# A change to a kernel

A Trainium2 kernel in raw Bass. Each change is traced through the code before it is run; then its result is given, and at the end why.

## The inputs

From the reference program:

~~~python
D_MODEL = 1024
BATCH = 1
SEQ = 256
DEPTH = 1
D_MIX = D_MODEL
D_POOL = D_MIX // 2
D_ATTN = D_MIX - D_POOL
POOL_WINDOWS = (2, 4, 8, 16)
N_POOL_GROUPS = len(POOL_WINDOWS)
POOL_GROUP_DIM = D_POOL // N_POOL_GROUPS
HEAD_DIM = 64
N_HEADS = D_ATTN // HEAD_DIM
DILATION_PAIRS = ((128, 1), (512, 4), (2048, 16))
Q_BLOCK = 128
D_PROJ_IN = D_POOL + 3 * D_ATTN
D_FF = 2816
N_MOD = 9
EPS = 1e-6
DEPTH_2 = 2
N_MIXERS = 2
N_HEADS_2 = D_MODEL // HEAD_DIM
MIX_WIDTH = N_HEADS_2 * HEAD_DIM
N_KV_A = max(1, N_HEADS_2 // 8)
N_KV_B = max(1, N_HEADS_2 // 4)
WINDOW = 128
MOBA_BLOCK = 256
MOBA_TOPK = 3
MOBA_Q_CHUNK = 16
ROPE_THETA = 10000.0
NORM_EPS = 1e-5
NEG = -1e30
N_LAYERS_A = (DEPTH_2 + 1) // 2
N_LAYERS_B = DEPTH_2 // 2
IN_A = 2 * MIX_WIDTH + 2 * N_KV_A * HEAD_DIM
IN_B = 2 * MIX_WIDTH + 2 * N_KV_B * HEAD_DIM
_drawn_inputs = setup_inputs
def setup_inputs(seed=0):
    out = dict(first_inputs(seed))
    for name, value in second_inputs(seed + 1).items():
        if name != "x":
            out[name + "_2"] = value
    return out
def setup_inputs(seed=0):
    import zlib
    import numpy as np
    out = dict(_drawn_inputs(seed))
    spreads = {}
    factors = {'b_ada': 2.69,
     'g_ffn1': 7.367,
     'g_mix': 4.872,
     'pool_scale': 5.284,
     'g_ffn2': 7.279,
     'norm_g_2': 8.0,
     'sinks_a_2': 5.317,
     'final_g_2': 2.943}
    for name, (base, spread) in spreads.items():
        noise = np.random.default_rng([zlib.crc32(name.encode()), seed]).standard_normal(out[name].shape)
        drawn = base * np.exp(spread * noise) if base else spread * noise
        out[name] = jnp.asarray(drawn.astype(out[name].dtype))
    for name, factor in factors.items():
        out[name] = (out[name] * factor).astype(out[name].dtype)
    return out
~~~

## The kernel

This version passes the check below. Parts that the changes do not touch are left out, as marked.

~~~python
from contextlib import ExitStack
import numpy as np
import concourse.bass as bass
from concourse import mybir
F32 = mybir.dt.float32
F32R = mybir.dt.float32r
ALU = mybir.AluOpType
ACT = mybir.ActivationFunctionType
AX_X = mybir.AxisListType.X
P = 128
S = 256
D = 1024
DC = D // P
F = 2816
UC = 256
UNIT = DC * UC
FB = F // UC
# ... lines 18 to 21 left out
SCALE = HD ** -0.5
MOD_UNITS = 9 * D // UC
MOD_START = 2 * D // UC
# ... lines 25 to 52 left out
def mixer_plan():
    u, p, r, h, g, y, z = 3 * FB, 0, 0, 0, 0, 0, 0
    mods = MOD_START
    plans = {}
    for name in ("pool", "window", "causal"):
# ... lines 58 to 66 stand in the diff
            for i in range(1, 4):
                order += [f"Q{i}", f"TPV{i - 1}", "ROTQ", f"Z{i}", f"SC{i}"]
            order += ["OUTA", "TPV3", "OUTB", "OUT1", "OUT2", "OUT3"]
        for what in order:
            kind, i = what.rstrip("0123456789"), what.lstrip("ABCDEFGHIJKLMNOPQRSTUVWXYZ")
            i = int(i) if i else 0
            st = dict(kind=kind, i=i, mixer=name)
            if kind in ("U", "K", "V", "KV", "Q", "Z", "W"):
                st.update(job=True, p=p, first=p == first_job)
# ... lines 76 to 86 left out
            elif kind in ("ROTK", "ROTQ"):
                st.update(r=r, p=p - 1 if kind == "ROTQ" else first_job)
                r += 1
            elif kind == "SC":
                st.update(h=h, local=h - first_head, rots=r, mods=mods, q=q)
                h += 4
            elif kind == "MOD":
                st["h"] = h
                mods = i + 2
            elif kind == "TPV":
                st.update(h=first_head + 4 * i, g=g, y=y, local=4 * i)
                g += 2
                y += 2
            elif kind in ("OUTA", "OUTB", "OUT"):
                st["u"] = u
                st["first_y"] = first_y
                if kind != "OUTA":
# ... lines 104 to 107 left out
        for st, after in zip(steps, steps[1:]):
            st["next"] = after
        if name == "pool":
            u += 3 * FB
        plans[name] = steps
# ... lines 113 to 128 stand in the diff
def build(nc, x, c, w_ada, b_ada, g_ffn1, w1_gate, w1_up, w1_down, g_mix, w_in, w_pool, pool_scale, w_out,
          g_ffn2, w2_gate, w2_up, w2_down, g_final, norm_g_2, w_in_a_2, sinks_a_2, w_in_b_2, w_out_2,
          final_g_2, shape_consts, out):
    with ExitStack() as ctx:
        def sb(name, shape, dt=F32):
            return ctx.enter_context(nc.sbuf_tensor(name, shape, dt))
        def sem(name):
            return ctx.enter_context(nc.semaphore(name))
# ... lines 137 to 139 left out
        ada = sb("ada", [P, 2, DC, UC])
        macc = sb("macc", [P, 2, UC])
# ... lines 142 to 148 left out
        xo = sb("xo", [P, 2, D])
# ... lines 150 to 170 left out
        cpad = sb("cpad", [P, DC, 32])
# ... lines 172 to 185 left out
        acc = [ctx.enter_context(nc.psum_tensor(f"acc{i}", [P, 512], F32)) for i in range(4)]
        sc = [ctx.enter_context(nc.psum_tensor(f"sc{i}", [P, 512], F32)) for i in range(2)]
        tp0 = ctx.enter_context(nc.psum_tensor("tp0", [P, 512], F32))
        stat = ctx.enter_context(nc.psum_tensor("stat", [P, 512], F32))
        tp = [tp0, acc[2]]
# ... lines 191 to 198 stand in the diff
        rowsB = kd[0:60, 1, 0:P]
        ident = consts[:, C_IDENT:C_IDENT + P]
        rotation = consts[:, C_ROT:C_ROT + P]
        cos2 = consts[:, C_COS:C_COS + S].unsqueeze(1).to_broadcast([P, 2, S])
        sin2 = consts[:, C_SIN:C_SIN + S].unsqueeze(1).to_broadcast([P, 2, S])
        cos1, sin1 = consts[:, C_COS:C_COS + S], consts[:, C_SIN:C_SIN + S]
        silu_g = tmp[:, 0:2, 0:S]
        hidden = tmp[:, 2:4, 0:S]
# ... lines 207 to 212 stand in the diff
        lo_done = sem("lo_done")
        ffn_used = sem("ffn_used")
        consts_in = sem("consts_in")
        wpool_in = sem("wpool_in")
        tables_in = sem("tables_in")
        late_in = sem("late_in")
        rows_in = sem("rows_in")
# ... lines 220 to 233 stand in the diff
        res_done = sem("res_done")
        sq_done = sem("sq_done")
        sqs_done = sem("sqs_done")
# ... lines 237 to 281 left out
        w_ada_v = by_chunk(w_ada[0])
# ... lines 283 to 293 left out
        def head_place(mixer, local):
            kv = {"pool": local // 2, "window": local // 8, "causal": local // 4}[mixer]
            v = {"pool": local, "window": local // 8, "causal": local // 4}[mixer]
            return local % 2, kv, HD * v
        @block.sync
        def _(sp):
            def load_unit(u, view, add=0, reps=None):
                if u >= NS or reps is not None:
                    sp.wait_ge(lo_done, u - NS + 1 + (3 * reps if reps is not None else 0))
                sp.dma_start(raw[:, u % NS, :].rearrange("p (c n) -> p c n", c=view.shape[1]),
# ... lines 304 to 312 stand in the diff
            sp.dma_start(rowsB[0:8, :], g_ffn1.rearrange("a (k p) -> (a k) p", p=P)).then_inc(rows_in, 16)
            sp.dma_start(rowsA, b_ada.rearrange("a (k p) -> (a k) p", p=P)).then_inc(rows_in, 16)
            for n, a in enumerate(START_ORDER):
                if n == 7:
                    load_unit(0, ffn_w[0][0][:, :, 0:UC])
                if n >= 4:
                    sp.wait_ge(row_done, n - 3)
                sp.dma_start(start_slots[n % 4], w_ada_v[:, :, a * UC:(a + 1) * UC]).then_inc(ada0_in[n % 4], 16)
            sp.wait_ge(row_done, 5)
            load_unit(1, ffn_w[0][1][:, :, 0:UC])
            for f in range(2):
                base = FFN_UNIT[f]
                gate, up, down = ffn_w[f]
                if f == 1:
                    load_unit(base, gate[:, :, 0:UC])
                    load_unit(base + 1, up[:, :, 0:UC])
                    load_ada(32)
                    load_ada(33)
                first = f == 0
                if first:
                    sp.wait_ge(row_done, 6)
                    load_unit(2, gate[:, :, UC:2 * UC])
                    load_unit(3, up[:, :, UC:2 * UC])
                    sp.wait_ge(row_done, MOD_START)
                    load_ada(8)
                    load_ada(9)
                    load_unit(4, down[:, 0:2, :])
                for start, end in ((1, 4), (4, FB - 1)) if first else ((0, 4), (4, FB - 1)):
                    with sp.Fori(start, end) as j:
                        u = base + 2
                        load_unit(u, gate[:, :, bass.ds(j * UC + UC, UC)], reps=j)
                        load_unit(u + 1, up[:, :, bass.ds(j * UC + UC, UC)], reps=j)
                        load_unit(u + 2, down[:, bass.ds(j * 2, 2), :], reps=j)
                        if first:
# ... lines 347 to 360 stand in the diff
                            continue
                        n = st["i"] if st["kind"] != "OUTB" else 0
                        if st["kind"] in ("OUTB", "OUT"):
                            load_unit(st["u"], out_w[name][:, :, n * UC:(n + 1) * UC])
                        else:
                            at = first_col[name][st["kind"]] + n * UC
                            load_unit(st["u"], in_w[name][:, :, at:at + UC])
                        for a in ada_after.get(st["u"], ()):
                            load_ada(a)
                if first:
                    sp.dma_start(fgain[:, :], final_g_2.rearrange("(a n) -> a n", a=1).to_broadcast([P, D])
                                 ).then_inc(late_in, 16)
                    sp.dma_start(sinks[:, :], sinks_a_2.to_broadcast([P, 16])).then_inc(late_in, 16)
            for j in range(4):
                sp.wait_ge(res_out, j + 1)
                sp.dma_start(out[0].rearrange("(b p) n -> p b n", p=P)[:, :, j * UC:(j + 1) * UC],
                             xo[:, :, j * UC:(j + 1) * UC]).then_inc(out_sent, 16)
            sp.wait_ge(out_sent, 64)
        @block.gpsimd
        def _(pool):
# ... lines 381 to 385 left out
            def product(a, reps=None):
                to = ada[:, ADA_SLOT[a]]
                pool.wait_ge(ada_in[ADA_SLOT[a]], ada_landings(a) + (16 * reps if reps is not None else 0))
                nc.gpsimd.tensor_tensor(to, to, c_mul, ALU.mult).then_inc(prod_done, 1)
            def add_squares(k):
                for m in range(1, 4):
# ... lines 392 to 395 left out
                    nc.gpsimd.tensor_tensor(std[:, :], first, sq[:, m], ALU.add).then_inc(sqs_done, 1)
            nc.gpsimd.memset(ones[:, :], 1.0).then_inc(set_done, 1)
            nc.gpsimd.memset(pw[:, :, :], 0.0).then_inc(set_done, 1)
            nc.gpsimd.memset(cpad[:, :, :], 0.0).then_inc(set_done, 1)
            pool.wait_ge(c_done, 1)
            product(8)
            product(9)
            with pool.Fori(0, FB - 1) as j:
                product(10, reps=j)
            def bias(h):
# ... lines 406 to 409 left out
                nc.gpsimd.tensor_tensor(alibi[:, h % 2], alibi[:, h % 2], consts[:, C_MULT:C_MULT + SW],
                                        ALU.add).then_inc(alibi_done, 1)
            def pooling(g):
                src = tmp[:, g]
                own = tmp[:, g, 8:8 + S]
                for i in range(g + 1):
                    to = pw[:, i % 2]
                    link(nc.gpsimd.tensor_tensor(to[:, 8:8 + S], src[:, 8:8 + S], src[:, 8 - 2 ** i:8 - 2 ** i + S],
                                                 ALU.add))
                    src = to
                win = src[:, 8:8 + S]
                link(nc.gpsimd.tensor_scalar(win, win, 1.0 / 2 ** (g + 1), None, ALU.mult))
                link(nc.gpsimd.tensor_tensor(win[:, 0:16], win[:, 0:16],
                                             consts[:, C_COUNT + 16 * g:C_COUNT + 16 * (g + 1)], ALU.mult))
# ... lines 424 to 430 stand in the diff
            bias(1)
            pool.wait_ge(hlo_done, FB)
            link(nc.gpsimd.memset(tmp[:, :, 0:8], 0.0))
            for st in PLANS["pool"]:
                if st["kind"] == "U":
                    pool.wait_ge(job_out, st["p"] + 1)
                    pooling(2 * st["i"])
                    pooling(2 * st["i"] + 1)
# ... lines 439 to 446 stand in the diff
            for k in range(3, 6):
                add_squares(k)
        @block.scalar
        def _(act):
            def high(u, reps=None, by=None):
# ... lines 452 to 454 left out
                act.wait_ge(landed[u % NS], n + 16 * reps if reps is not None else n)
                nc.scalar.activation(whi[:, u % NS], raw[:, u % NS], ACT.Copy).then_inc(hi_done, 1)
# ... lines 457 to 467 left out
            def deviation(k):
                act.wait_ge(ss_done, DC + 5 * k)
                eps = tiny[:, 0:1] if k <= 3 else tiny[:, 1:2]
                nc.scalar.activation(std[:, :], ss_ps, ACT.Sqrt, bias=eps, scale=1.0 / D).then_inc(std_done, 1)
            def norm_high(k, chunks=range(DC)):
                for m in chunks:
# ... lines 474 to 485 stand in the diff
                pair = bank[:, :].rearrange("p (b n) -> p b n", b=2)
                kind, i, mixer = st["kind"], st["i"], st["mixer"]
                if kind == "U":
                    ins = nc.scalar.activation(tmp[:, 2 * i:2 * i + 2, 8:8 + S], pair, ACT.Copy)
                elif kind == "K":
                    to = kd[:, 2 * i:2 * i + 2] if mixer == "pool" else kraw[:, :, :]
                    ins = nc.scalar.activation(to, pair, ACT.Copy)
                elif kind == "V":
                    ins = nc.scalar.activation(vv[:, :, UC * i:UC * (i + 1)], pair, ACT.Copy)
                elif kind == "KV":
                    nc.scalar.activation(kraw[:, 0], bank[:, 0:S], ACT.Copy)
                    ins = nc.scalar.activation(vv[:, :, 0:P], bank[:, S:2 * S].rearrange("p (b n) -> p b n", b=2),
                                               ACT.Copy)
                elif kind == "Q":
                    ins = nc.scalar.activation(qT[:, :, :] if mixer == "pool" else qraw[:, :, :], pair, ACT.Copy,
                                               scale=SCALE)
                elif kind == "Z":
                    if i:
                        act.wait_ge(og_done, z_pairs[mixer] + 2 * i)
                    ins = nc.scalar.activation(sz[:, :, :], pair, ACT.Tanh, scale=0.5)
                else:
                    if i:
                        act.wait_ge(ylo_done, st["y"])
                    for n in range(2):
                        ch = 48 + 2 * i + n
                        ins = nc.scalar.activation(kraw[:, n], pair[:, n], ACT.Copy, scale=gainT[:, ch:ch + 1])
# ... lines 512 to 514 left out
                if kind == "W":
                    act.wait_ge(job_out, st["p"] + 1)
                    nc.scalar.activation(yhi[:, 2 * i:2 * i + 2], kraw[:, :, :], ACT.Copy).then_inc(yhi_done, 1)
                else:
                    high(st["u"] + NS)
            def duplicate(st):
                act.wait_ge(rope_done, st["r"] + 1)
                for half in range(2):
                    for src in range(2):
                        if st["mixer"] == "window":
                            to, of = kd[64 * half:64 * half + 64, src], kraw[64 * src:64 * src + 64, 0]
                        else:
                            to, of = kd[64 * half:64 * half + 64, src::2], kraw[64 * src:64 * src + 64, :]
# ... lines 528 to 541 left out
            def probabilities(st, n):
                h = st["h"] + n
                act.wait_ge(tp_done, h + 1)
                nc.scalar.activation(probT[:, h % 2], tp[h % 2][:, 0:SW], ACT.Copy).then_inc(pt_done, 1)
            def outputs(st, early):
# ... lines 547 to 551 left out
                for n in range(2):
                    g = st["g"] + n
                    act.wait_ge(og_done, g + 1)
                    nc.scalar.activation(yhi[:, y_chunk(st, n)], og[:, g % 2], ACT.Copy).then_inc(yhi_done, 1)
            def mixer(name):
                before = None
                for st in PLANS[name]:
# ... lines 559 to 563 left out
                    elif st["kind"] == "ROTK":
                        duplicate(st)
                    elif st["kind"] == "SC":
# ... lines 567 to 569 left out
                    elif st["kind"] == "TPV":
# ... lines 571 to 574 left out
                    elif st["kind"] in ("OUTB", "OUT"):
# ... lines 576 to 578 left out
                        else:
                            k = MIX_NORM[name] + 1
                            act.wait_ge(delta, DC * RESIDUAL[k] + 2 * j + 2)
                            if j == 0:
                                load_sqrt(k)
# ... lines 584 to 593 stand in the diff
                done = (FB * 3 - 1) * f
                def silu(i, reps=None):
                    add = reps if reps is not None else 0
                    if n0 + i > 0:
                        act.wait_ge(hid_done, n0 + i + add)
                    nc.scalar.activation(silu_g, sc[0][:, :].rearrange("p (b n) -> p b n", b=2),
                                         ACT.Silu).then_inc(silu_done, 1)
                def hidden_high(i, reps=None, buf=0):
                    act.wait_ge(hid_done, n0 + i + 1 + (reps if reps is not None else 0))
                    nc.scalar.activation(hid_hi[buf][:, :, :], hidden, ACT.Copy).then_inc(hhi_done, 1)
# ... lines 604 to 610 left out
                with act.Fori(0, FB - 2) as j:
# ... lines 612 to 636 left out
            nc.scalar.activation(cpad[:, :, 0], gainT[:, 52:60], ACT.Silu).then_inc(c_done, 1)
# ... lines 638 to 674 left out
            nc.scalar.activation(fst[:, 1], fst[:, 0], ACT.Sqrt, bias=tiny[:, 1:2], scale=1.0 / D).then_inc(fstd_done, 1)
        @block.vector
        def _(dve):
# ... lines 678 to 682 left out
            def low(u, reps=None):
                if u >= UNITS:
                    return
                dve.wait_ge(hi_done, u + 1 + (3 * reps if reps is not None else 0))
                nc.vector.tensor_tensor(wlo[:, u % NS], raw[:, u % NS], whi[:, u % NS].bitcast(F32),
                                        ALU.subtract).then_inc(lo_done, 1)
            def residual(k, chunks=range(DC)):
                for m in chunks:
# ... lines 691 to 695 left out
                    else:
                        gate = mod[:, 40 + m:41 + m] if k == 2 else gate_h[:, k // 2, m:m + 1]
                        ins = nc.vector.scalar_tensor_tensor(out=hT[:, m], in0=upd, scalar=gate, in1=hT[:, m],
                                                             op0=ALU.mult, op1=ALU.add)
# ... lines 700 to 703 left out
            def normalise(k):
                if k > 0:
                    inverse_deviation(k)
                for m in range(DC + 1):
# ... lines 708 to 717 left out
                    if m > 0 and k != 3:
                        n = m - 1
                        dve.wait_ge(nhi_done, DC * tnum[k] + n + 1)
                        nc.vector.scalar_tensor_tensor(out=nlo[:, n], in0=tn[:, n % 4], scalar=norm_shift(k, n),
                                                       in1=nhi[:, n].bitcast(F32), op0=ALU.add,
# ... lines 723 to 731 stand in the diff
                                        ALU.add).then_inc(macc_done, 1)
# ... lines 733 to 739 stand in the diff
            def coefficient(k, lo=0, up=8):
                return nc.vector.scalar_tensor_tensor(
                    out=coefA[:, k, lo:up], in0=mod[:, 24 * k + 8 + lo:24 * k + 8 + up], scalar=1.0,
                    in1=gainT[:, gain_col[k] + lo:gain_col[k] + up], op0=ALU.add, op1=ALU.mult)
            def copy_row(n):
                dve.wait_ge(row_done, n + 1)
# ... lines 746 to 751 stand in the diff
                nc.vector.tensor_tensor(mod[:, 0:16].rearrange("p (k n) -> p k n", k=2)[:, :, both],
                                        pair_ps[i][:, 0:4].rearrange("p (k n) -> p k n", k=2),
                                        biasT[:, 0:16].rearrange("p (k n) -> p k n", k=2)[:, :, both],
                                        ALU.add).then_inc(mod_done, 2)
                dve.wait_ge(mod_done, 2 * i + 2)
                link(coefficient(0, 2 * i, 2 * i + 2))
            def normalise_pair(i):
# ... lines 759 to 763 left out
                for m in (2 * i, 2 * i + 1):
                    dve.wait_ge(nhi_done, m + 1)
                    nc.vector.scalar_tensor_tensor(out=nlo[:, m], in0=tn[:, m % 4], scalar=norm_shift(0, m),
                                                   in1=nhi[:, m].bitcast(F32), op0=ALU.add,
                                                   op1=ALU.subtract).then_inc(nlo_done, 1)
            def job(st):
# ... lines 770 to 774 left out
                elif st["kind"] == "Q" and st["next"]["kind"] in ("TPV", "ROTK") or st["next"]["kind"] == "SC":
# ... lines 776 to 778 left out
            def rope(st):
# ... lines 780 to 783 left out
                if one:
                    src, ps = kraw[:, 0], rot_ps[:, 0:S]
                    a, b, to, co, si = rope_c[:, 0], rope_s[:, 0], kraw[:, 0], cos1, sin1
                else:
                    src = kraw[:, :, :] if st["kind"] == "ROTK" else qraw[:, :, :]
                    ps = rot_ps[:, :].rearrange("p (b n) -> p b n", b=2)
                    a, b, co, si = rope_c, rope_s, cos2, sin2
                    to = kraw[:, :, :] if st["kind"] == "ROTK" else qT[:, :, :]
# ... lines 792 to 795 left out
                nc.vector.tensor_tensor(to, a, b, ALU.add).then_inc(rope_done, 1)
# ... lines 797 to 829 left out
            def outputs(st):
                for n in range(2):
# ... lines 832 to 841 left out
                    ch = y_chunk(st, n)
# ... lines 843 to 845 left out
            def mixer(name):
                before, query = None, None
                for st in PLANS[name]:
# ... lines 849 to 853 left out
                    elif kind in ("ROTK", "ROTQ"):
# ... lines 855 to 857 left out
                    elif kind == "SC":
# ... lines 859 to 869 left out
                    elif kind == "TPV":
                        outputs(st)
                        if name == "pool" and before["kind"] == "Q":
                            low(before["u"] + NS)
                    elif kind in ("OUTB", "OUT"):
                        if name != "causal":
# ... lines 876 to 884 stand in the diff
            def gate(st):
                dve.wait_ge(job_out, st["p"] + 1)
                pair = acc[st["p"] % 2][:, :].rearrange("p (b n) -> p b n", b=2)
                nc.vector.scalar_tensor_tensor(out=sz[:, :, :], in0=sz[:, :, :], scalar=1.0, in1=pair, op0=ALU.add,
                                               op1=ALU.mult).then_inc(z_done, 1)
            def ffn(f):
                base, n0 = FFN_UNIT[f], FB * f
                done = (FB * 3 - 1) * f
                up_ps = sc[1][:, :].rearrange("p (b n) -> p b n", b=2)
                def hidden_product(i, reps=None):
                    add = reps if reps is not None else 0
                    dve.wait_ge(silu_done, n0 + i + 1 + add)
                    if n0 + i > 0:
                        dve.wait_ge(hlo_done, n0 + i + add)
                    nc.vector.tensor_tensor(hidden, silu_g, up_ps, ALU.mult).then_inc(hid_done, 1)
                def hidden_low(i, reps=None, buf=0):
                    dve.wait_ge(hhi_done, n0 + i + 1 + (reps if reps is not None else 0))
# ... lines 902 to 908 left out
                if f == 0:
                    reduce_products(8)
                    reduce_products(9)
                    mod_out(8, 1)
                for start, end in ((0, FB - 2),) if f == 0 else ((0, 2), (2, 6), (6, FB - 2)):
                    with dve.Fori(start, end) as j:
# ... lines 915 to 921 left out
                        if f == 0:
                            mod_out(9, 1, reps=j)
                            reduce_products(10, reps=j)
                    if end == 2:
                        reduce_products(32)
                        reduce_products(33)
                    elif end == 6:
                        mod_out(32)
                        reduce_products(34)
                        reduce_products(35)
                n = FB - 2
# ... lines 933 to 939 left out
                if f == 0:
                    mod_out(9 + n, 1)
                    reduce_products(10 + n)
                if f == 1:
                    mod_out(34)
                    dve.wait_ge(mod_done, MOD_UNITS)
                    link(nc.vector.tensor_scalar(gate_h[:, 1], mod[:, 64:72], 0.5, None, ALU.mult))
                else:
                    dve.wait_ge(mod_done, 19)
# ... lines 949 to 957 stand in the diff
            dve.wait_ge(rows_t, 2)
            nc.vector.tensor_copy(biasT[:, :], sc[0][:, 0:72]).then_inc(gains_done, 1)
            nc.vector.tensor_copy(gainT[:, :], sc[0][:, 128:188]).then_inc(gains_done, 1)
            dve.wait_ge(c_done, 1)
            for m in range(DC):
                dve.wait_ge(x_t, 2 * (m // 2) + 2)
                nc.vector.tensor_copy(hT[:, m], acc[m // 2][:, (m % 2) * S:(m % 2 + 1) * S]).then_inc(res_done, 1)
# ... lines 965 to 972 left out
                pair_out(i)
                normalise_pair(i)
            low(1)
# ... lines 976 to 981 stand in the diff
            dve.wait_ge(mod_done, 32)
            link(coefficient(2))
            normalise(2)
# ... lines 985 to 987 left out
            low(FFN_UNIT[1] + 3 * FB + 2)
            normalise(4)
            dve.wait_ge(late_in, 32)
            mixer("window")
            normalise(5)
            low(PLANS["causal"][0]["u"] + 2)
            mixer("causal")
            dve.wait_ge(fss_done, 4)
            nc.vector.tensor_reduce(fst[:, 0], fss[:, :, :], AX_X, ALU.add).then_inc(fsum_done, 1)
            dve.wait_ge(fstd_done, 1)
            link(nc.vector.reciprocal(fst[:, 2], fst[:, 1]))
            for j in range(4):
                for b in range(2):
                    ins = nc.vector.scalar_tensor_tensor(
                        out=xo[:, b, j * UC:(j + 1) * UC], in0=acc[j][:, b * S:(b + 1) * S],
                        scalar=fst[:, 2, b:b + 1], in1=fgain[:, j * UC:(j + 1) * UC], op0=ALU.mult, op1=ALU.mult)
                ins.then_inc(res_out, 1)
        @block.tensor
        def _(pe):
            mm = nc.tensor.matmul
            def split_product(to, stat_hi, stat_lo, mov_hi, mov_lo, first, last):
                mm(to, stat_hi, mov_hi, start=first, stop=False, skip_group_check=True)
                mm(to, stat_hi, mov_lo, start=False, stop=False, skip_group_check=True)
                return mm(to, stat_lo, mov_hi, start=False, stop=last, skip_group_check=True)
            def sum_squares(k, m, first, last=False):
                if m is None:
# ... lines 1014 to 1016 left out
                src = std[:, :] if m is None else sq[:, m % 4]
                mm(ss_ps, ones[:, :], src, start=first, stop=last).then_inc(ss_done, 1)
            def sums_within(k, n):
                if n == 6:
                    sum_squares(k, None, True)
                elif n == 7:
                    sum_squares(k, 4, False)
                    sum_squares(k, 5, False)
            def sums_after(k):
                sum_squares(k, 6, False)
# ... lines 1027 to 1033 stand in the diff
                ins.then_inc(mod_cols, 1)
            def ada_rows(n):
                pe.wait_ge(ada0_in[n % 4], 16 * (n // 4 + 1))
                if n >= 2:
                    pe.wait_ge(macc_done, n - 1)
# ... lines 1039 to 1044 stand in the diff
                for at, n in ((2, 2 * i), (0, 2 * i + 1)):
                    pe.wait_ge(macc_done, n + 1)
                    for m in range(2):
                        ins = mm(pair_ps[i][:, at + m:at + m + 1], macc[:, n % 2, m * P:(m + 1) * P], ones[:, 0:1],
                                 start=True, stop=True)
                    ins.then_inc(mod_cols, 1)
            def project(bank, slot, k=None, chunks=(0, 1), over=range(DC)):
                hi, lo = rows8(whi, slot), rows8(wlo, slot)
                order = [(m, ch) for m in chunks for ch in range(DC)]
                if k is not None:
                    order = [(m, ch) for ch in over for m in chunks]
                for m, ch in order:
                    if k is not None and m == 0:
                        pe.wait_ge(nlo_done, DC * tnum[k] + ch + 1)
                    at = slice(m * P, (m + 1) * P)
                    ins = split_product(bank[:, m * S:(m + 1) * S], hi[:, ch, at], lo[:, ch, at],
                                        nhi[:, ch], nlo[:, ch], ch == 0 and (k is None or m == 0), ch == DC - 1)
                return ins
            def project_rows(bank, slot, col, width, at0):
                hi, lo = rows8(whi, slot), rows8(wlo, slot)
                for b in range(2):
                    for ch in range(DC):
                        tok = slice(b * P, (b + 1) * P)
                        to = bank[:, at0 + b * width:at0 + (b + 1) * width]
                        w = slice(col, col + width)
                        mm(to, nhi[:, ch, tok], hi[:, ch, w], start=(ch == 0), stop=False, skip_group_check=True)
                        mm(to, nhi[:, ch, tok], lo[:, ch, w], start=False, stop=False, skip_group_check=True)
                        ins = mm(to, nlo[:, ch, tok], hi[:, ch, w], start=False, stop=(ch == DC - 1),
                                 skip_group_check=True)
                return ins
            def job(st):
# ... lines 1076 to 1080 left out
                bank = acc[p % 2]
                if kind == "W":
                    pe.wait_ge(pooled, 2 * st["i"] + 2)
                    pe.wait_ge(wpool_in, 16)
                    for n in range(2):
                        g = 2 * st["i"] + n
                        ins = mm(bank[:, n * S:(n + 1) * S], wpool[:, g], tmp[:, g, 8:8 + S], start=True, stop=True)
# ... lines 1088 to 1091 left out
                k = MIX_NORM[st["mixer"]] if st["first"] else None
                if kind == "V" and st["next"]["kind"] == "SC":
                    scores(st["next"], (0, 1))
                if kind == "V":
                    ins = project_rows(bank, u % NS, 0, UC, 0)
                elif kind == "KV":
                    project(bank, u % NS, k, chunks=(0,))
# ... lines 1099 to 1104 stand in the diff
                elif kind == "Z":
                    project(bank, u % NS, chunks=(0,))
                    scores(st["next"], (0, 1))
                    ins = project(bank, u % NS, chunks=(1,))
# ... lines 1109 to 1111 left out
            def rotate(st):
# ... lines 1113 to 1117 left out
                if st["kind"] == "ROTK" and st["mixer"] == "window":
                    mm(rot_ps[:, 0:S], rotation, kraw[:, 0], start=True, stop=True).then_inc(rot_done, 1)
                else:
                    src = kraw if st["kind"] == "ROTK" else qraw
                    mm(rot_ps[:, :], rotation, src[:, :, :].rearrange("p b n -> p (b n)"), start=True,
                       stop=True).then_inc(rot_done, 1)
            def scores(st, heads):
                if st["mixer"] == "pool":
                    pe.wait_ge(job_out, st["q"] + 1)
                    pe.wait_ge(mod_done, st["mods"])
                else:
                    pe.wait_ge(rope_done, st["rots"])
                    pe.wait_ge(kd_done, 1 if st["mixer"] == "window" else 2)
                for n in heads:
# ... lines 1132 to 1135 left out
                    part = slice(64 * half, 64 * half + 64)
# ... lines 1137 to 1147 left out
            def values(st, pair):
# ... lines 1149 to 1152 left out
                to = o_ps[pair]
# ... lines 1154 to 1171 left out
            def y_ready(st, ch):
                pe.wait_ge(ylo_done, st["first_y"] + (ch // 2 + 1 if ch < 4 else ch - 1)
# ... lines 1174 to 1183 left out
            def out_rows(st, j, b, chunks, last):
                hi, lo = rows8(whi, st["u"] % NS), rows8(wlo, st["u"] % NS)
                tok = slice(b * P, (b + 1) * P)
                to = acc[j][:, b * S:(b + 1) * S]
                for ch in chunks:
# ... lines 1189 to 1192 left out
                    ins = mm(to, ylo[:, ch, tok], hi[:, ch], start=False, stop=last and ch == chunks[-1],
                             skip_group_check=True)
# ... lines 1195 to 1201 left out
            def out_step(st, before):
# ... lines 1203 to 1205 left out
                early, late = range(0, 6), range(6, 8)
# ... lines 1207 to 1234 left out
                if kind == "OUTB":
                    out_product(st, 0, 0, late, False, True).then_inc(delta, 1)
                    out_product(st, 0, 1, late, False, True).then_inc(delta, 1)
# ... lines 1238 to 1243 left out
            def mixer(name):
                before = None
                for st in PLANS[name]:
# ... lines 1247 to 1249 left out
                    elif kind in ("ROTK", "ROTQ"):
                        if before["kind"] != "TPV":
                            rotate(st)
                    elif kind == "SC":
                        if st["next"]["kind"] == "OUTA" and name == "pool":
                            scores(st, (0, 1))
                        else:
                            scores(st, (2, 3) if before["kind"] in ("Z", "V") else range(4))
                    elif kind == "TPV":
# ... lines 1259 to 1269 stand in the diff
                def gate(u, i, reps=None, norm=None):
                    add = reps if reps is not None else 0
                    pe.wait_ge(lo_done, u + 1 + 3 * add)
                    if n0 + i > 0:
                        pe.wait_ge(silu_done, n0 + i + add)
                    if norm == 0:
                        project(sc[0], u % NS, norm, over=range(0, 2))
                        pair_sums(3)
                    project(sc[0], u % NS, norm, over=range(2 if norm == 0 else 0, DC)).then_inc(ffn_used, 1)
                def up(u, i, reps=None):
                    add = reps if reps is not None else 0
                    pe.wait_ge(lo_done, u + 1 + 3 * add)
                    if n0 + i > 0:
                        pe.wait_ge(hid_done, n0 + i + add)
                    project(sc[1], u % NS).then_inc(ffn_used, 1)
                def down(u, i, reps=None, buf=0):
                    add = reps if reps is not None else 0
                    hi, lo = rows2(whi, u % NS), rows2(wlo, u % NS)
                    first = reps is None and i == 0
                    pe.wait_ge(lo_done, u + 1 + 3 * add)
                    pe.wait_ge(hlo_done, n0 + i + 1 + add)
                    for m in range(DC):
                        for n in range(2):
                            at = slice(m * P, (m + 1) * P)
                            ins = split_product(acc[m // 2][:, (m % 2) * S:(m % 2 + 1) * S], hi[:, n, at], lo[:, n, at],
# ... lines 1295 to 1301 left out
                if f == 0:
                    mod_sum(8, mod1_ps[:, 0:2])
# ... lines 1304 to 1306 left out
                if f == 0:
                    pe.wait_ge(mod_done, 9)
                    mod_sum(9, mod1_ps[:, 0:2])
                for start, end in ((1, FB - 1),) if f == 0 else ((1, 3), (3, FB - 1)):
                    with pe.Fori(start, end) as j:
# ... lines 1312 to 1316 left out
                        if f == 0:
                            pe.wait_ge(mod_done, 9 + j)
                            mod_sum(9, mod1_ps[:, 0:2], reps=j)
                    if end == 3:
                        mod_sum(32, mod1_ps[:, 0:2])
                        mod_sum(33, mod1_ps[:, 2:4])
                for m, ins in down(base + 32, FB - 1, buf=1):
                    ins.then_inc(delta, 1)
                    if f == 0 and m == 5:
                        mod_sum(19, mod2_ps[:, 0:2])
                    if f == 1 and m == 1:
# ... lines 1328 to 1334 stand in the diff
            nc.tensor.transpose(sc[0][:, 128:188], rowsB, ident[0:60, 0:60]).then_inc(rows_t, 1)
            pe.wait_ge(x_in, 16)
            for m in range(DC):
                for b in range(2):
                    at = (m % 2) * S + b * P
                    ins = nc.tensor.transpose(acc[m // 2][:, at:at + P], xo[:, b, m * P:(m + 1) * P], ident)
                ins.then_inc(x_t, 1)
# ... lines 1342 to 1355 left out
            mixer("pool")
# ... lines 1357 to 1370 left out
        for st in PLANS[name]:
# ... lines 1372 to 1394 left out
~~~

## The check

Each version is built for the chip and then run in the instruction-level simulator with its race detector on. The run must end, and the outputs must be finite and agree with the reference within bounds. A version can fail by a data race, a semaphore race, a deadlock, NaN or inf, wrong values, a read of memory that it has not written, or a refusal by the build. The simulator fills memory that was never written with NaN and refuses most reads of bytes that still belong to an earlier tile.

## Change 1, to the kernel above

~~~diff
--- before.py
+++ after.py
@@ -58,9 +58,9 @@
         steps = []
         first_job, first_head, first_pair, first_y, first_rot = p, h, g, y, r
         if name == "pool":
-            order = ["U0", "MAC20", "U1", "K0", "MOD20", "MAC22", "K1", "V0", "MOD22", "MAC24", "Q0", "V1",
-                     "SC0", "W0", "W1", "MOD24", "MAC26", "Q1", "TPV0", "SC1", "OUTA", "MOD26", "TPV1", "MAC28",
-                     "OUTB", "OUT1", "MOD28", "MAC30", "OUT2", "MOD30", "OUT3"]
+            order = ["U0", "ROW23", "U1", "MOD22", "ROW24", "K0", "ROW25", "K1", "MOD24", "ROW26", "V0", "ROW27", "Q0",
+                     "MOD26", "ROW28", "V1", "SC0", "ROW29", "W0", "MOD28", "ROW30", "W1", "ROW31", "Q1", "TPV0",
+                     "MOD30", "SC1", "OUTA", "TPV1", "OUTB", "OUT1", "OUT2", "OUT3"]
         else:
             order = ["KV0", "Q0"] if name == "window" else ["K0", "V0", "Q0"]
             order += ["ROTK", "ROTQ", "Z0", "SC0"]
@@ -113,16 +113,18 @@
     assert u == 3 * FB + 12 + 3 * FB + 13 + 14
     return plans, u
 PLANS, UNITS = mixer_plan()
+BY_ROWS = range(20, 32)
 ADA_SLOT = {a: 1 if 9 <= a < 20 else a % 2 for a in range(MOD_START, MOD_UNITS)}
+ADA_SLOT.update({a: (0, 2, 1)[(a - 20) % 3] for a in BY_ROWS})
+def macc_slot(a):
+    return a % 2 if a in BY_ROWS else ADA_SLOT[a]
 def ada_landings(a):
     return 16 * sum(ADA_SLOT[n] == ADA_SLOT[a] for n in range(MOD_START, a + 1))
-def by_act(a):
-    return 20 <= a < 32 and a % 2 == 1 or a == 22
-def products(a, act):
-    return sum(by_act(n) == act for n in range(MOD_START, a + 1))
+def products(a):
+    return sum(n not in BY_ROWS for n in range(MOD_START, a + 1))
+def slot_before(a):
+    return max([n for n in range(MOD_START, a) if ADA_SLOT[n] == ADA_SLOT[a]], default=-1)
 START_ORDER = (4, 0, 5, 1, 6, 2, 7, 3)
-def slot_before(a):
-    return max([n for n in range(MOD_START, a) if ADA_SLOT[n] == ADA_SLOT[a]], default=-1) + 1
 FFN_UNIT = (0, 3 * FB + 12)
 FFN_NORM = (0, 2)
 RESIDUAL = {1: 0, 2: 1, 3: 2, 5: 3}
@@ -191,8 +193,9 @@
         rot_ps = sc[0]
         o_ps = [acc[3], stat]
         ss_ps = stat[:, 0:S]
-        mod1_ps, mod2_ps = stat[:, S:S + 4], sc[0][:, 0:4]
+        mod1_ps, mod2_ps, mod3_ps = stat[:, S:S + 4], sc[0][:, 0:4], acc[3][:, 0:4]
         row_ps = acc[0:2]
+        late_row_ps = tp0
         pair_ps = [tp0, acc[2], acc[3], sc[1]]
         rope_c, rope_s = tn[:, 0:2], tn[:, 2:4]
         rowsA = kd[0:72, 0, 0:P]
@@ -207,6 +210,7 @@
         hid_hi = [hhi, yhi[:, 0:2]]
         hid_lo = [hlo, ylo[:, 0:2]]
         start_slots = [raw[:, n, :].rearrange("p (c n) -> p c n", c=DC) for n in (1, 2)] + [ada[:, 0], ada[:, 1]]
+        ada_at = [ada[:, 0], ada[:, 1], xo[:, :, :].rearrange("p b n -> p (b n)").rearrange("p (c n) -> p c n", c=DC)]
         c_mul = cpad[:, :, 0:1].to_broadcast([P, DC, UC])
         landed = [sem(f"landed{s}") for s in range(NS)]
         hi_done = sem("hi_done")
@@ -220,14 +224,13 @@
         x_in = sem("x_in")
         ada0_in = [sem(f"ada0_in{s}") for s in range(4)]
         row_done = sem("row_done")
-        ada_in = [sem(f"ada_in{s}") for s in range(2)]
+        ada_in = [sem(f"ada_in{s}") for s in range(3)]
         set_done = sem("set_done")
         rows_t = sem("rows_t")
         gains_done = sem("gains_done")
         c_done = sem("c_done")
         x_t = sem("x_t")
         prod_done = sem("prod_done")
-        aprod_done = sem("aprod_done")
         macc_done = sem("macc_done")
         mod_cols = sem("mod_cols")
         mod_done = sem("mod_done")
@@ -304,9 +307,14 @@
                              view).then_inc(landed[u % NS], 16)
             def load_ada(a, reps=None):
                 col = a * UC if reps is None else reps * UC + a * UC
-                if slot_before(a):
-                    sp.wait_ge(macc_done, slot_before(a) + (reps if reps is not None else 0))
-                sp.dma_start(ada[:, ADA_SLOT[a]], w_ada_v[:, :, bass.ds(col, UC)]).then_inc(ada_in[ADA_SLOT[a]], 16)
+                last = slot_before(a)
+                if last in BY_ROWS:
+                    sp.wait_ge(row_done, MOD_START + last - 20 + 1)
+                elif last >= 0:
+                    sp.wait_ge(macc_done, last + 1 + (reps if reps is not None else 0))
+                elif ADA_SLOT[a] == 2:
+                    sp.wait_ge(x_t, DC)
+                sp.dma_start(ada_at[ADA_SLOT[a]], w_ada_v[:, :, bass.ds(col, UC)]).then_inc(ada_in[ADA_SLOT[a]], 16)
             sp.dma_start(xo[:, :, :], x[0].rearrange("(b p) n -> p b n", p=P)).then_inc(x_in, 16)
             sp.dma_start(consts[:, 0:P], shape_consts[:, 0:P]).then_inc(consts_in, 16)
             sp.dma_start(rowsB[52:60, :], c.rearrange("a (k p) -> (a k) p", p=P)).then_inc(rows_in, 16)
@@ -347,14 +355,16 @@
                             load_ada(10, reps=j - 1)
                     if end == 4 and first:
                         sp.dma_start(consts[:, P:C_END], shape_consts[:, P:C_END]).then_inc(tables_in, 16)
+                        load_ada(20)
+                        load_ada(21)
                     elif end == 4:
                         load_ada(34)
                         load_ada(35)
                 load_unit(base + 32, down[:, 2 * (FB - 1):2 * FB, :])
                 if first:
                     sp.dma_start(wpool[:, :, :], w_pool[0].rearrange("g c d -> c g d")).then_inc(wpool_in, 16)
-                    ada_after = {3 * FB: (19,), 3 * FB + 1: (20,), 3 * FB + 2: (21,), 3 * FB + 5: (22, 23), 3 * FB + 7: (24, 25),
-                                 3 * FB + 9: (26, 27), 3 * FB + 10: (28, 29), 3 * FB + 11: (30, 31)}
+                    ada_after = {3 * FB: (19,), 3 * FB + 2: (22,), 3 * FB + 3: (23,), 3 * FB + 4: (24, 25), 3 * FB + 5: (26,),
+                                 3 * FB + 6: (27,), 3 * FB + 7: (28,), 3 * FB + 8: (29,), 3 * FB + 9: (30,), 3 * FB + 10: (31,)}
                 for name in ("pool",) if first else ("window", "causal"):
                     for st in PLANS[name]:
                         if "u" not in st or st["kind"] == "OUTA":
@@ -424,7 +434,6 @@
                 ins = nc.gpsimd.tensor_tensor(own, win, own, ALU.subtract)
                 ins.then_inc(pooled, 1)
                 pool.wait_ge(pooled, g + 1)
-            product(20)
             add_squares(1)
             pool.wait_ge(tables_in, 16)
             bias(0)
@@ -439,8 +448,6 @@
                 elif st["kind"] == "SC":
                     for h in range(max(2, 4 * st["i"]), 4 * st["i"] + 4):
                         bias(h)
-                elif st["kind"] == "MAC" and st["i"] > 20 and not by_act(st["i"]):
-                    product(st["i"])
             add_squares(2)
             for a in range(32, MOD_UNITS):
                 product(a)
@@ -474,12 +481,6 @@
                     act.wait_ge(t_done, DC * tnum[k] + m + 1)
                     nc.scalar.activation(nhi[:, m], tn[:, m % 4], ACT.Identity,
                                          bias=norm_shift(k, m)).then_inc(nhi_done, 1)
-            def product(a):
-                to = ada[:, ADA_SLOT[a]]
-                act.wait_ge(ada_in[ADA_SLOT[a]], ada_landings(a))
-                for ch in range(DC):
-                    ins = nc.scalar.activation(to[:, ch], to[:, ch], ACT.Copy, scale=cpad[:, ch, 0:1])
-                ins.then_inc(aprod_done, 1)
             def job(st):
                 act.wait_ge(job_done, st["p"] + 1)
                 bank = acc[st["p"] % 2]
@@ -584,10 +585,6 @@
                             squares(k, range(2 * j, 2 * j + 2))
                         if j < 3 or name == "causal":
                             high(st["u"] + NS)
-                    elif st["kind"] == "MAC":
-                        if by_act(st["i"]):
-                            product(st["i"])
-                        product(st["i"] + 1)
                     before = st
             def ffn(f):
                 base, n0 = FFN_UNIT[f], FB * f
@@ -723,9 +720,9 @@
                                                        op1=ALU.subtract).then_inc(nlo_done, 1)
             def reduce_products(a, reps=None):
                 add = reps if reps is not None else 0
-                dve.wait_ge(aprod_done if by_act(a) else prod_done, products(a, by_act(a)) + add)
-                slot = ADA_SLOT[a]
-                last = max([n for n in range(a) if (n % 2 if n < MOD_START else ADA_SLOT[n]) == slot], default=-1)
+                dve.wait_ge(prod_done, products(a) + add)
+                slot = macc_slot(a)
+                last = max([n for n in range(a) if (n % 2 if n < MOD_START else macc_slot(n)) == slot], default=-1)
                 if last >= 0:
                     dve.wait_ge(mod_cols, last + 1 + add)
                 nc.vector.tensor_reduce(macc[:, slot], ada[:, slot].rearrange("p c n -> p n c"), AX_X,
@@ -733,7 +730,8 @@
             def mod_out(a, count=2, reps=None):
                 n = 2 * count
                 dve.wait_ge(mod_cols, a + count + (reps if reps is not None else 0))
-                ps = (mod2_ps if 19 <= a < 32 and reps is None or a == 34 else mod1_ps)[:, 0:n]
+                late = reps is None and 19 <= a
+                ps = (mod3_ps if late and 22 <= a < 30 else mod2_ps if late and a != 32 else mod1_ps)[:, 0:n]
                 at = 2 * a if reps is None else reps * 2 + 2 * a
                 nc.vector.tensor_tensor(mod[:, bass.ds(at, n)], ps, biasT[:, bass.ds(at, n)],
                                         ALU.add).then_inc(mod_done, count)
@@ -746,6 +744,10 @@
                 if n >= 2:
                     dve.wait_ge(mod_cols, n - 1)
                 nc.vector.tensor_copy(macc[:, n % 2], row_ps[n % 2][:, 0:UC]).then_inc(macc_done, 1)
+            def copy_late_row(a):
+                dve.wait_ge(row_done, MOD_START + a - 20 + 1)
+                dve.wait_ge(mod_cols, a - 1)
+                nc.vector.tensor_copy(macc[:, a % 2], late_row_ps[:, 0:UC]).then_inc(macc_done, 1)
             def pair_out(i):
                 dve.wait_ge(mod_cols, 2 * i + 2)
                 both = slice(2 * i, 2 * i + 2)
@@ -876,9 +878,8 @@
                             residual(MIX_NORM[name] + 1, range(2 * st["i"], 2 * st["i"] + 2))
                         if st["i"] < 3 or name == "causal":
                             low(st["u"] + NS)
-                    elif kind == "MAC":
-                        reduce_products(st["i"])
-                        reduce_products(st["i"] + 1)
+                    elif kind == "ROW":
+                        copy_late_row(st["i"])
                     elif kind == "MOD":
                         mod_out(st["i"])
                     before = st
@@ -949,9 +950,12 @@
                     link(nc.vector.tensor_scalar(gate_h[:, 0], mod[:, 16:24], 0.5, None, ALU.mult))
                 residual(FFN_NORM[f] + 1)
                 if f == 0:
+                    copy_late_row(20)
+                    copy_late_row(21)
                     mod_out(19, 1)
                     dve.wait_ge(mod_done, 20)
                     link(coefficient(1))
+                    mod_out(20)
             nc.vector.memset(tiny[:, 0:1], EPS1)
             nc.vector.memset(tiny[:, 1:2], EPS2)
             nc.vector.memset(tiny[:, 2:3], 0.0).then_inc(set_done, 1)
@@ -976,6 +980,7 @@
             low(2)
             ffn(0)
             normalise(1)
+            copy_late_row(22)
             low(FFN_UNIT[0] + 3 * FB + 2)
             dve.wait_ge(tables_in, 16)
             mixer("pool")
@@ -1027,7 +1032,7 @@
                 sum_squares(k, 7, False, True)
             def mod_sum(a, to, reps=None):
                 pe.wait_ge(macc_done, a + 1 + (reps if reps is not None else 0))
-                slot = ADA_SLOT[a]
+                slot = macc_slot(a)
                 for n in range(2):
                     ins = mm(to[:, n:n + 1], macc[:, slot, n * P:(n + 1) * P], ones[:, 0:1],
                              start=True, stop=True)
@@ -1039,6 +1044,14 @@
                 for ch in range(DC):
                     part = slice(32 * (ch % 4), 32 * (ch % 4) + 32)
                     ins = mm(row_ps[n % 2][part, 0:UC], cpad[:, ch, :], start_slots[n % 4][:, ch, :], start=ch < 4,
+                             stop=ch >= 4, skip_group_check=True)
+                ins.then_inc(row_done, 1)
+            def late_rows(a):
+                pe.wait_ge(ada_in[ADA_SLOT[a]], ada_landings(a))
+                pe.wait_ge(macc_done, a)
+                for ch in range(DC):
+                    part = slice(32 * (ch % 4), 32 * (ch % 4) + 32)
+                    ins = mm(late_row_ps[part, 0:UC], cpad[:, ch, :], ada_at[ADA_SLOT[a]][:, ch, :], start=ch < 4,
                              stop=ch >= 4, skip_group_check=True)
                 ins.then_inc(row_done, 1)
             def pair_sums(i):
@@ -1099,6 +1112,9 @@
                     ins = project_rows(bank, u % NS, P, P, S)
                 elif kind == "Q" and st["next"]["kind"] == "TPV":
                     project(bank, u % NS, chunks=(0,))
+                    if st["mixer"] == "pool":
+                        pe.wait_ge(macc_done, BY_ROWS[-1] + 1)
+                        pe.wait_ge(mod_done, 30)
                     transposes(st["next"], 0)
                     transposes(st["next"], 1)
                     ins = project(bank, u % NS, chunks=(1,))
@@ -1259,11 +1275,16 @@
                         attend(st, before["kind"] == "Q")
                     elif kind in ("OUTA", "OUTB", "OUT"):
                         out_step(st, before)
+                    elif kind == "ROW":
+                        late_rows(st["i"])
                     elif kind == "MOD":
-                        if st["h"]:
+                        ps = mod3_ps
+                        if st["i"] == 30:
                             pe.wait_ge(sm_read, st["h"])
-                        mod_sum(st["i"], mod2_ps[:, 0:2])
-                        mod_sum(st["i"] + 1, mod2_ps[:, 2:4])
+                            ps = mod2_ps
+                        pe.wait_ge(mod_done, st["i"])
+                        mod_sum(st["i"], ps[:, 0:2])
+                        mod_sum(st["i"] + 1, ps[:, 2:4])
                     before = st
             def ffn(f):
                 base, n0, k = FFN_UNIT[f], FB * f, FFN_NORM[f]
@@ -1328,7 +1349,15 @@
                         mod_sum(34, mod2_ps[:, 0:2])
                         mod_sum(35, mod2_ps[:, 2:4])
                     sums_within(k + 1, m)
+                if f == 0:
+                    late_rows(20)
+                    late_rows(21)
                 sums_after(k + 1)
+                if f == 0:
+                    pe.wait_ge(mod_done, 20)
+                    mod_sum(20, mod2_ps[:, 0:2])
+                    mod_sum(21, mod2_ps[:, 2:4])
+                    late_rows(22)
             pe.wait_ge(consts_in, 16)
             pe.wait_ge(rows_in, 128)
             nc.tensor.transpose(sc[0][:, 0:72], rowsA, ident[0:72, 0:72]).then_inc(rows_t, 1)
~~~

### Trace

**Step 1. The hunks in order.**
- Pool order: MAC steps go, ROW23..ROW31 come in, MOD steps move.
- Tables: BY_ROWS is 20..31. ADA_SLOT for them cycles 0,2,1. `macc_slot`, `products(a)` and `slot_before` (default -1) change.
- PSUM names: `mod3_ps` is in acc[3], `late_row_ps` is tp0.
- `ada_at[2]` is a view of `xo`. `ada_in` has three semaphores and `aprod_done` is gone.
- SP: `load_ada` waits on row_done, macc_done or x_t; 20 and 21 load early; new `ada_after`.
- GpSimd and ACT: products of 20..31 removed.
- DVE: `copy_late_row`, new bank choice in `mod_out`, calls at the end of ffn(0) and before the pool mixer.
- PE: `late_rows`, waits in Q1, the MOD branch, the end of ffn(0).

**Step 2. Slots and landings.** Slot 0 takes 8,20,23,26,29,32,34. Slot 1 takes 9..19,22,25,28,31,33,35. Slot 2 takes 21,24,27,30. `ada_landings` gives 32 for 20, 16 for 21, 192 for 22 and 96 for 32. Each load follows the consumption of its slot's last tile, so each semaphore has one DMA in flight. The Trainium skill's DMA page warns about two sharing one semaphore; that does not arise here.

**Step 3. Are slots overwritten early?** Load 20: last is 8, wait macc_done >= 9, so reduce 8 has read it. Load 21 writes `xo` after `x_t >= 8`; the x transposes give one increment per m, eight in all. Load 22: last 19, macc_done >= 20. Load 23: row_done >= 9, which is eight starting rows plus row 20. Load 31: last 28, row_done >= 17. Load 32: last 29, row_done >= 18. Load 33: last 31, row_done >= 20. The view is 2*1024 = 8*256 elements. The final DVE write of `xo` comes after `copy_late_row(30)`, which waited for row_done 19. Other users of `xo` in the left-out lines cannot be judged.

**Step 4. Counts of macc_done.** Eight start rows, then reduces 8..19, give 20. Copies 20..31 give 32 and reduces 32..35 give 36. So "macc_done >= a+1" still means unit a is in macc. `products(8)` = 1, `products(10)` = 3 plus reps, `products(19)` = 12, `products(32)` = 13. GpSimd does 8, 9, ten loop trips, then 32..35, so they agree.

**Step 5. Reuse of macc.** `copy_late_row(20)` writes slot 0 after mod_cols >= 19; its last user was 8. Row 21 writes slot 1 after mod_cols >= 20, and 19 has been summed. Row 26 waits 25, which covers 24. Row 31 waits 30, which covers 29. `reduce_products(32)`: slot 0, last 30, wait 31. Closed by `dve.wait_ge(mod_cols, a - 1)`.

**Step 6. End of ffn(0): a cycle?** PE: late_rows(20) needs ada 20 and macc_done 20, both without the residual. late_rows(21) needs macc_done 21, copied by DVE after `residual(1)`. Does that residual need `sums_after`, now behind late_rows(21)? It needs `delta`, issued in the down loop. The squares of 4 and 5 are consumed in `sums_within`, before late_rows, and 6 and 7 take slots 2 and 3, whose earlier contents GpSimd added. No printed line makes the residual wait for `sums_after`. DVE copies 20 and 21, then `mod_out(19, 1)` needs mod_cols 20, given at m == 5. mod_done becomes 20, PE sums 20 and 21, and `mod_out(20)` needs 22. The DVE's normalise(1) needs only the sums already issued. late_rows(22) needs ada 22, issued after unit 35, which waits for unit 32's low part.

**Step 7. Pool mixer, first trips.** DVE copies row 22 before the mixer. PE: U0; late_rows(23) waits macc_done 23; U1; MOD22 waits mod_done 22, then macc_done 23 and 24. DVE: U0, row 23 (mod_cols 22 is met), U1, mod_out(22) at mod_cols 24, row 24 at 23. A middle trip: K1, MOD24 needs macc_done 26, given by ROW25 before K1. The last: ROW29 gives 30, MOD28 needs 30, ROW30 and ROW31 follow.

**Step 8. SP in the mixer.** The slot count is in left-out lines, but the loop's three units per trip with `u % NS` fit NS = 3. Pool units are U0 33, U1 34, K0 35, K1 36, V0 37, Q0 38, V1 39, Q1 40, OUTB 41 and on. Load 37 waits lo_done 35, ada 25 waits row_done 11 (row 22). Load 38 waits low(35); ada 26 waits row 23, whose ada was issued after 36. Load 39 waits low(36), done at U0; ada 27 waits row 24, after U1, with ada 24 already issued. Load 41 waits low(38) at K0; ada 29 waits row 26, after K1. Load 43 waits low(40) at V0; ada 31 waits row 28, after Q0 and V0. Each wait points at a step whose own loads come earlier. No cycle.

**Step 9. tp0.** late_rows(a) waits macc_done >= a, so the DVE has read the previous row. It writes four quadrants, start for ch 0..3 and then accumulation, which fits the skill's PSUM rule that `first_mm` clears per bank and quadrant. All rows precede Q1. Before Q1's transposes into tp0, `pe.wait_ge(macc_done, BY_ROWS[-1] + 1)` waits for 32, and DVE does ROW31 before Q1.

**Step 10. acc[3] and sc[0].** MOD22's write to acc[3] follows macc_done 23, so residual(1)'s read is over. Later MODs wait `mod_done, st["i"]`. `o_ps[0]` is the same bank, and Q1 waits mod_done 30, reached by mod_out(28). The DVE picks mod3 for 22..28, mod2 for 19, 20, 30 and 34, mod1 for 32; PE picks the same. In sc[0], SC0 waits mods = 28, beyond mod_out(20). MOD30 waits sm_read 4, and SC1 waits mod_done 32 before scoring. DVE's mod_out(30) comes after TPV0 and before SC1, as on PE.

**Step 11. Adjacency.** V1 is still followed by SC0, Q1 by TPV0, SC1 by OUTA, and the job order is unchanged. SC1's `before` is now MOD30, but the pool branch tests `next`. OUTB's `before` becomes TPV1, as TPV3 is in the other mixers. The left-out body of `out_step` is not guessed at.

**Step 12. Values.** cpad has silu(c) in column 0 and zeros elsewhere, so each quadrant holds one partial row plus zeros; `ones` sums all partitions. Gate units 20..23 are out by MOD22, well before residual 2; 24..31 are out by MOD30, and `coefficient(2)` waits mod_done 32.

**Step 13. Weighing.** No fault found. The riskiest new access is the late row in tp0 against Q1's transposes, closed by the wait for macc_done 32; next is acc[3], closed by mod_done 30. The residual risk is in left-out bodies that read `before` or `xo`. The forecast is a pass.

Verdict before the run: it passes the check (chance of passing: 82 in 100).

### Result

The version passed the check. It also gave the right result on a Trainium2 chip.

## Why change 1 passed

A near version deadlocked:

~~~text
DeadlockException: Deadlock detected!
simulate(): machine quiescent with 15 timeline(s) still parked — deadlock:
  Core 0: SP waits for DVE, DVE waits for PL, PL waits for SP.
  The program has branches, so an instruction said to be still to come may never run.
  Core 0: SP is stuck at I-6735 (FusedRegOps, just before kernel.py:319): macc_done (Sem126) is 10 and must be >= 11. DVE I-1486 (TensorReduce, kernel.py:730) would add 1, but comes 1 instruction after I-1485, where DVE is stuck; 17 more instructions would add to it.
[cut]
~~~

From that version to this one:

~~~diff
--- before.py
+++ after.py
@@ -126,6 +126,4 @@
     return max([n for n in range(MOD_START, a) if ADA_SLOT[n] == ADA_SLOT[a]], default=-1)
 START_ORDER = (4, 0, 5, 1, 6, 2, 7, 3)
-def slot_before(a):
-    return max([n for n in range(MOD_START, a) if ADA_SLOT[n] == ADA_SLOT[a]], default=-1) + 1
 FFN_UNIT = (0, 3 * FB + 12)
 FFN_NORM = (0, 2)
~~~

The place where this most easily breaks is the refill of a single-slot buffer inside the ffn(0) loop. Units 9 to 19 all use slot 1, so `load_ada(10, reps=j - 1)` may start only when unit 9 has been reduced. The wait is `sp.wait_ge(macc_done, last + 1 + (reps if reps is not None else 0))`. With the single `slot_before`, `last` is 9 on the first trip and the threshold is 10: eight starting rows plus reduces 8 and 9.

The near version kept a second, later `slot_before`, which already ended in `+ 1`. Python binds the later one, so `last` became 10 and the threshold 11. The eleventh increment is `reduce_products(10)`, which needs Pool's `product(10, reps=j)`, which needs ada 10, which SP is holding back.

The message gives exactly this: "macc_done (Sem126) is 10 and must be >= 11", DVE's next `TensorReduce` would add 1, and SP waits for DVE, DVE for PL, PL for SP. Removing the duplicate is the whole difference. The rule comes from the code: a refill may wait for the slot's previous consumer, never for a count that its own data produces. The simulator and a chip run both passed this version.

The trace in hindsight. Step 3 is the deciding one: its thresholds ("last is 8, wait macc_done >= 9", "last 19, macc_done >= 20") use the unshifted `slot_before` that the new `load_ada` expects. It did not run `load_ada(10)` in the loop, where the near version stopped at 10 against 11, and step 1 did not record that the old `+ 1` definition goes. Step 6 on what the residual and normalise(1) need, and step 8 on NS = 3, rested partly on left-out lines, as did the doubts about other users of `xo` and the body of `out_step`. The pass found no fault there on this run.

To carry over. When a change moves a `+ 1` between a helper and its callers, check that one definition of the helper remains, and compute the first loop trip's threshold against the increments available before the load it guards.
